# A change to a kernel

A Trainium2 kernel in raw Bass. Each change is traced through the code before it is run; then its result is given, and at the end why.

## The inputs

From the reference program:

~~~python
D_MODEL = 1024
BATCH = 1
SEQ = 256
DEPTH = 2
GRID_W = 64
CTX_LEN = 256
N_MIXERS = 3
HEAD_DIM = 64
ROPE_BASE = 10000.0
ROPE_PAIRS_PER_AXIS = HEAD_DIM // 4
Q_BLOCK = 128
NORM_EPS = 1e-6
NEG_INF = -1e30
DIFF_HEADS = D_MODEL // (2 * HEAD_DIM)
NA_HEADS = D_MODEL // HEAD_DIM
NA_KH_MAX = 8
NA_KW = 16
SWA_HEADS = D_MODEL // HEAD_DIM
SWA_KV_HEADS = SWA_HEADS // 4
SWA_WINDOW = 128
D_FF = 2816
CONV_W = 3
N_LAYERS_A = (DEPTH + N_MIXERS - 1) // N_MIXERS
N_LAYERS_B = (DEPTH + N_MIXERS - 2) // N_MIXERS
N_LAYERS_C = (DEPTH + N_MIXERS - 3) // N_MIXERS
N_BRANCH = 4
BRANCH_WIDTH = D_MODEL // N_BRANCH
NSA_HEADS = BRANCH_WIDTH // HEAD_DIM
NSA_CMP_LEN = 32
NSA_CMP_STRIDE = 16
NSA_CMP_HIDDEN = 2 * HEAD_DIM
NSA_SEL_LEN = 64
NSA_N_SEL = 16
NSA_WINDOW = 512
NSA_FORCE_BONUS = 1.0e4
POOL_WINDOWS = (2, 4, 8, 16)
POOL_GROUP = BRANCH_WIDTH // len(POOL_WINDOWS)
CONV_WIDTH = 3
FOX_HEADS = BRANCH_WIDTH // HEAD_DIM
ROPE_THETA = 500000.0
ROPE_DIM = HEAD_DIM // 4
def setup_inputs(seed=0):
    out = dict(first_inputs(seed))
    for name, value in second_inputs(seed + 1).items():
        if name != "x":
            out[name + "_2"] = value
    return out
def setup_inputs(seed=0):
    import zlib
    import numpy as np
    out = dict(_drawn_inputs(seed))
    spreads = {}
    factors = {'cmp_pos_2': 4.752, 'cmp_b1_2': 23.454, 'cmp_b2_2': 8.0}
    for name, (base, spread) in spreads.items():
        noise = np.random.default_rng([zlib.crc32(name.encode()), seed]).standard_normal(out[name].shape)
        drawn = base * np.exp(spread * noise) if base else spread * noise
        out[name] = __import__('jax').numpy.asarray(drawn.astype(out[name].dtype))
    for name, factor in factors.items():
        out[name] = (out[name] * factor).astype(out[name].dtype)
    return out
~~~

## The kernel

This version passes the check below. Parts that the changes do not touch are left out, as marked.

~~~python
from contextlib import ExitStack
import concourse.bass as bass
import numpy as np
from concourse import mybir
F32 = mybir.dt.float32
F32R = mybir.dt.float32r
U32 = mybir.dt.uint32
ALU = mybir.AluOpType
ACT = mybir.ActivationFunctionType
AX = mybir.AxisListType.X
P = 128
D = 1024
DT = 8
FF = 2816
FT = 22
HALF_FT = 11
# ... lines 17 to 53 left out
SM, NSM = small_plan()
# ... lines 55 to 89 left out
    for names, ps in ((("c2", "s2"), t.astype(f)), (("cmpc", "cmps"), (np.arange(16) * 16 + 31).astype(f))):
# ... lines 91 to 117 left out
    def add(key, pool_every=1, run=True):
# ... lines 119 to 161 left out
        for key, ks in at.items():
# ... lines 163 to 207 left out
        return 8, 144
    return 8, 256
def unit_products(key):
    kind, l = key[0], key[1]
    if kind == "br":
# ... lines 213 to 218 stand in the diff
SHAPE = [unit_shape(k) for k in KEYS]
GEMM_BEFORE = {}
gemm_count = 0
for key_ in RUNS:
    GEMM_BEFORE[key_] = gemm_count
    gemm_count += unit_products(key_)
def product(key, j=0):
    return GEMM_BEFORE[key] + j + 1
def product_end(v):
    return GEMM_BEFORE[KEYS[v]] + unit_products(KEYS[v])
SPLIT_UNITS = [v for v, k_ in enumerate(KEYS) if k_[0] != "ada"]
SPLIT_AT = {v: u for u, v in enumerate(SPLIT_UNITS)}
def lo_plan():
# ... lines 232 to 234 left out
    for v in range(NU):
        if v not in SPLIT_AT:
            value.append(None)
            continue
# ... lines 239 to 247 left out
    ends = (0, (nk + 1) // 2 * n, nk * n)
    return ends[h], ends[h + 1]
NORM_T = {0: 512, 1: 512, 2: 512, 3: 256, 5: 256, 6: 256, 7: 256}
NORM_AT = {n: a for a, n in enumerate(NORM_T)}
PRESUM = {n: 0 if n in (0, 5) else 6 for n in NORM_T}
# ... lines 253 to 264 stand in the diff
def sums_before(n):
    return sum(SUMS[a] for a in NORM_T if a < n)
def presums_before(n):
    return sum(max(PRESUM[a] - 1, 0) for a in NORM_T if a < n)
def split_base(n):
    return DT * sum(SPLIT_HALVES[:SPLIT_NORMS.index(n)])
def bass_two_block_decoder(nc, wstream, first, small, consts, late, rpb, xin, out):
    ctx = ExitStack()
    with ctx:
# ... lines 274 to 277 left out
        SMALL = sb("SMALL", [P, NSM])
        CONST = sb("CONST", [P, NCO])
        X = sb("X", [P, DT, 512])
# ... lines 281 to 283 left out
        NH = sb("NH", [P, DT, 512], F32R)
        NL = sb("NL", [P, DT, 512], F32R)
# ... lines 286 to 291 left out
        STAT = sb("STAT", [P, 12, 20])
# ... lines 293 to 296 left out
        Q, K, V, HH, HL = [None] * 2, [None] * 2, [None] * 2, [None] * 2, [None] * 2
        with ExitStack() as scope:
            Q[0] = sb("Q0", [P, DT, 512], F32, scope)
            K[0] = sb("K0", [P, DT, 512], F32, scope)
# ... lines 301 to 306 left out
        with ExitStack() as scope:
# ... lines 308 to 310 left out
            BI = sb("BI", [P, 2, 2, 16, 64], F32, scope)
# ... lines 312 to 331 left out
        bank = [SC[:, i, :] for i in range(4)]
        bank += [ctx.enter_context(nc.psum_tensor(f"ps{i}", [P, 512], F32))[:, :] for i in range(4, 8)]
        NB, AB = bank[6], bank[7]
        def small_at(name, a, n=1):
            if name in LATE:
                return LATEC[:, LATE[name] + a:LATE[name] + a + n]
            return SMALL[:, SM[name] + a:SM[name] + a + n]
# ... lines 339 to 361 left out
        w_hi, w_lo_v, w_lo_p, gemm = (sem(n) for n in ("w_hi", "w_lo_v", "w_lo_p", "gemm"))
        c_silu, c_zero, lam_v, lam_exp = (sem(n) for n in ("c_silu", "c_zero", "lam_v", "lam_exp"))
        ada_row, ada_fin, ada_par, amod = (sem(n) for n in ("ada_row", "ada_fin", "ada_par", "amod"))
        x_res, x_sq, x_sq_v, sq_acc, sq_sum, g_pair = (
            sem(n) for n in ("x_res", "x_sq", "x_sq_v", "sq_acc", "sq_sum", "g_pair"))
# ... lines 367 to 369 left out
        qk_sb, rot_v, rot_c, v_sb = (sem(n) for n in ("qk_sb", "rot_v", "rot_c", "v_sb"))
        att_qk, att_mask, att_max, att_exp, att_r, att_tr, att_pt, att_pv, att_o = (
# ... lines 372 to 379 left out
        raw_hi, raw_lo, raw_copy, raw_rs, x_gain = (sem(n) for n in ("raw_hi", "raw_lo", "raw_copy", "raw_rs", "x_gain"))
# ... lines 381 to 389 left out
        def load_unit(e, v):
            size = SHAPE[v][0] * SHAPE[v][1]
            if v >= 3 and v - 3 not in SPLIT_AT:
                e.wait_ge(gemm, product(KEYS[v - 3]))
# ... lines 394 to 399 left out
        def split_hi(e, u):
# ... lines 401 to 404 left out
            if u >= 3:
                e.wait_ge(gemm, product_end(SPLIT_UNITS[u - 3]))
            for h in range(2):
                a, z = cut(v, h)
                e.activation(WH[:, u % 3, a:z], RAW[:, v % 3, a:z], ACT.Copy).then_inc(w_hi, 1)
# ... lines 410 to 419 left out
        def weights(key):
            v = UNIT_OF[key]
            nk, n = SHAPE[v]
            view = lambda t: t[:, SPLIT_AT[v] % 3, 0:nk * n].rearrange("p (k n) -> p k n", k=nk)
            return v, view(WH), view(WL)
        def wait_weights(e, v, k):
            nk = SHAPE[v][0]
            for h, first in enumerate((0, (nk + 1) // 2)):
                if k == first:
                    e.wait_ge(w_lo_p if LO_ON_POOL[v][h] else w_lo_v, LO_VALUE[v][h])
        def mm3(e, o, lh, ll, rh, rl, start, stop):
            e.matmul(o, lh, rh, start=start, stop=False)
            e.matmul(o, lh, rl, start=False, stop=False)
            return e.matmul(o, ll, rh, start=False, stop=stop)
# ... lines 434 to 454 left out
        def dve_ada(e, b):
            l, t = b // 3, 16 * (b % 3)
            bias = small_at("adab", 48 * l + t, 16).rearrange("p (j q) -> p j q", j=4).unsqueeze(3)
# ... lines 458 to 494 left out
        def dve_first(e, j):
            bias = SMALL[:, SM["adab"] + j:SM["adab"] + j + 16:8].unsqueeze(2).to_broadcast([P, 2, 2])
# ... lines 497 to 511 left out
        def act_square(e, n, m):
            if n == 0:
                e.wait_ge(d_x[m // 4], 16)
            else:
                e.wait_ge(x_res, x_ready(n, m))
                if m >= 2:
                    wait_sq_taken(e, n, m - 2)
                else:
                    before = [a for a in NORM_T if a < n][-1]
                    if before == 0:
                        e.wait_ge(sq_sum, 1)
                    else:
                        wait_sq_taken(e, before, DT - 2 + m)
            e.activation(sq_tile(n, m), X[:, m, 0:NORM_T[n]], ACT.Square).then_inc(x_sq, 1)
# ... lines 526 to 573 left out
        def dve_double_gain(e):
# ... lines 575 to 580 left out
            e.tensor_tensor(G12[:, :], g, small_at("normg", 0, 8), ALU.mult).then_inc(g_pair, 1)
# ... lines 582 to 630 left out
        def act_norm(e, n, m, free):
            H, base = NORM_T[n] // 256, split_base(n)
            if m == 0 and free:
                e.wait_ge(gemm, free)
# ... lines 635 to 638 left out
            for v, a, z in halves(n):
                e.wait_ge(n_scaled, base + m * H + v + 1)
                if n >= 4:
                    e.activation(NH[:, m, a:z], TMP[:, m % 3, a:z], ACT.Copy).then_inc(n_hi, 1)
                    continue
                e.activation(NH[:, m, a:z], TMP[:, m % 3, a:z], ACT.Identity,
                             bias=norm_shift(n, m, v)).then_inc(n_hi, 1)
                if m % 2:
                    e.wait_ge(n_hi, base + m * H + v + 1)
                    e.activation(TMP[:, m % 3, a:z], TMP[:, m % 3, a:z], ACT.Identity,
                                 bias=norm_shift(n, m, v)).then_inc(n_shift, 1)
# ... lines 650 to 660 left out
        def pool_norm_lo(e, n, m):
            H, base = NORM_T[n] // 256, split_base(n)
            for v, a, z in halves(n):
# ... lines 664 to 666 left out
                e.tensor_tensor(NL[:, m, a:z], TMP[:, m % 3, a:z], NH[:, m, a:z].bitcast(F32),
                                ALU.subtract).then_inc(n_lo_p, 1)
        XH, XL = NH[:, :, 256:512], NL[:, :, 256:512]
        def act_raw_hi(e, l, m):
            e.wait_ge(x_res, x_ready(5 + l, m))
            if l == 0 and m == 0:
                e.wait_ge(g_pair, 4)
            e.activation(XH[:, m, :], X[:, m, 0:256], ACT.Copy, scale=norm_gain(5 + l, m, 0)).then_inc(raw_hi, 1)
        def dve_raw_lo(e, l, m):
            e.wait_ge(raw_hi, 8 * l + m + 1)
            e.scalar_tensor_tensor(out=XL[:, m, :], in0=X[:, m, 0:256], scalar=norm_gain(5 + l, m, 0),
                                   in1=XH[:, m, :].bitcast(F32), op0=ALU.mult, op1=ALU.subtract).then_inc(raw_lo, 1)
# ... lines 679 to 691 left out
        def pe_wide(e, key, outs, T, xh, xl, wait_x, abreast=False):
            v, wh, wl = weights(key)
            nk = SHAPE[v][0]
            if abreast:
                for k in range(nk):
                    wait_weights(e, v, k)
                    wait_x(k)
                    for j, o in enumerate(outs):
                        mm = mm3(e, o, wh[:, k, P * j:P * j + P], wl[:, k, P * j:P * j + P], xh[:, k, 0:T],
                                 xl[:, k, 0:T], k == 0, k == nk - 1)
                        if k == nk - 1:
                            mm.then_inc(gemm, 1)
                return
            for j, o in enumerate(outs):
                for k in range(nk):
                    if j == 0:
                        wait_weights(e, v, k)
# ... lines 709 to 715 stand in the diff
            for k in ks:
                wait_weights(e, v, k)
                wait_x(e, k)
                for j, o in enumerate(outs):
                    mm = mm3(e, o[:, :], wh[:, k, P * j:P * j + P], wl[:, k, P * j:P * j + P], NH[:, k, :], NL[:, k, :],
                             k == 0, k == DT - 1)
                    if k == DT - 1:
                        mm.then_inc(gemm, 1)
        def pe_tiles(e, key, b, js, ks, xh, xl, wait_x):
            v, wh, wl = weights(key)
            for k in ks:
                wait_weights(e, v, k)
                wait_x(k)
                for j in js:
                    o = b[:, 256 * j:256 * j + 256]
                    w = slice(P * j, P * j + P)
                    e.matmul(o, wh[:, k, w], xh[:, k, 0:256], start=k == 0 and j == 0, stop=False, skip_group_check=True)
                    e.matmul(o, wh[:, k, w], xl[:, k, 0:256], start=False, stop=False, skip_group_check=True)
                    mm = e.matmul(o, wl[:, k, w], xh[:, k, 0:256], start=False, stop=k == DT - 1, skip_group_check=True)
            return mm
        def pe_halves(e, key, b, wait_x):
            pe_tiles(e, key, b, (0, 1), range(DT), NH, NL, wait_x).then_inc(gemm, 1)
        def pe_tall(e, key, banks_, n, wait_x):
            v, wh, wl = weights(key)
            for q in range(2 * len(banks_)):
                o = banks_[q // 2][:, 256 * (q % 2):256 * (q % 2) + n]
                for k in range(8):
# ... lines 743 to 745 left out
                    c = slice(q * P, q * P + P)
                    mm = mm3(e, o, NH[:, k, c], NL[:, k, c], wh[:, k, 0:n], wl[:, k, 0:n], k == 0, k == 7)
                if q % 2 == 1:
                    mm.then_inc(gemm, 1)
        def nothing(k):
# ... lines 751 to 759 left out
        def pe_qkv(e, l):
            n = 2 * l
            late_ada = iter(range(DT))
            for u, i in enumerate(QKV_ORDER[l]):
                b = qk_slot(u)
                if l == 0 and u < 3:
                    continue
                if u >= 3:
                    e.wait_ge(qk_sb, qk_outputs_before(l, u - 2))
                if l == 1:
                    for k in QKV_ADA.get(("qkv", 1, i), ()):
# ... lines 771 to 774 left out
                wait_x = (lambda k: pe_wait_norm(e, n, k)) if u == 0 else nothing
                if l == 1 and i < 4:
                    pe_wide(e, ("qkv", l, i), [bank[b][:, 0:256], bank[b][:, 256:512]], 256, NH, NL, wait_x)
                else:
                    pe_wide(e, ("qkv", l, i), [bank[b][:, :], bank[b + 1][:, :]], 512, NH, NL, wait_x, u == 0)
                if l == 0:
                    for _ in range((0, 0, 0, 2, 2, 2, 1, 1)[i]):
                        pe_ada(e, 1, next(late_ada))
            for i in range(4):
                b = qk_slot(8 + i)
                if l == 0 and i == 1:
# ... lines 786 to 793 stand in the diff
                key = ("qkv", l, i)
                split_hi(e, ahead(key))
                b, isq = qk_slot(u), i < 4
                dst, scale = (Q[l], 0.125) if isq else (K[l], 1.0)
                if l == 1 and isq:
                    e.wait_ge(gemm, product(key))
                    e.activation(dst[:, 2 * i:2 * i + 2, :], pair(bank[b]), ACT.Copy, scale=scale).then_inc(qk_sb, 1)
                else:
                    for j in range(2):
                        m = 2 * (i % 4) + j
                        o = bank[b + j]
                        e.wait_ge(gemm, product(key, j))
                        if l == 1:
                            e.activation(dst[:, m, :], o[:, :], ACT.Copy, scale=scale).then_inc(qk_sb, 1)
                            if (u, j) == (3, 1):
                                load_bias(e, 1)
                            continue
                        n = 2 * u + j
                        e.activation(dst[:, m, 256:512], o[:, 256:512], ACT.Copy, scale=scale).then_inc(qk_sb, 1)
# ... lines 813 to 815 left out
                        e.activation(TMP[:, n % 4, 0:256], o[:, 0:256], ACT.Copy, scale=scale).then_inc(qk_sb, 1)
                if l == 0 and i == 7:
                    act_ada_row(e, 1)
                if l == 1 and u == 4:
                    act_ada_row(e, 5)
            for i in range(4):
# ... lines 822 to 827 stand in the diff
                if l == 1 and i == 2:
                    e.activation(STAT[:, 11, 16:17], ONE, ACT.Exp)
                if l == 0 or i < 3:
                    split_hi(e, ahead(key))
        def dve_qkv(e, l):
            for u, i in enumerate(QKV_ORDER[l]):
                split_lo(e, ahead(("qkv", l, i)), False)
                dst = Q[0] if i < 4 else K[0]
                for j in range(2 if l == 0 else 0):
                    n, m = 2 * u + j, 2 * (i % 4) + j
                    a, s = TMP[:, n % 4, 0:256], TMP[:, n % 4, 256:512]
                    e.wait_ge(qk_sb, 2 * n + 2)
# ... lines 840 to 848 left out
            for i in range(3 if l else 4):
                split_lo(e, ahead(("qkv", l, 8 + i)), False)
        def pool_qkv(e, l):
            for u, i in enumerate(QKV_ORDER[l]):
                split_lo(e, ahead(("qkv", l, i)), True)
                dst = Q[0] if i < 4 else K[0]
                for j in range(2 if l == 0 else 0):
                    n, m = 2 * u + j, 2 * (i % 4) + j
                    e.wait_ge(qk_sb, 2 * n + 2)
                    e.tensor_tensor(dst[:, m, 0:256], TMP[:, n % 4, 0:256], const_at("c1", 0, 256),
                                    ALU.mult).then_inc(rot_c, 1)
            if l == 1:
                pool_bias(e, 1, 0)
                pool_bias(e, 1, 1)
            for i in range(3 if l else 4):
                split_lo(e, ahead(("qkv", l, 8 + i)), True)
# ... lines 865 to 888 left out
        def pe_diff(e):
            for n in range(DIFF_STEPS):
                for age, j in each_step(n, 10, 32):
# ... lines 892 to 903 left out
                    if age == 4:
# ... lines 905 to 909 left out
                        mm.then_inc(att_tr, 1)
                    if age == 0:
                        if j == 0:
                            e.wait_ge(v_sb, 8)
                        if j % 4 == 0:
                            e.wait_ge(qk_sb, 2 * (8 + h) + 2)
                            e.wait_ge(rot_v, 3 * (8 + h) + 3)
                        if j >= 2:
                            e.wait_ge(att_exp, 2 * (j - 1))
                        for i in range(2):
                            ps = slice(64 * i, 64 * i + 64)
                            e.matmul(bank[2 * (j % 2) + i][:, 0:nk], Q[0][ps, h, qt * P:qt * P + P], K[0][ps, h, k0:512],
                                     start=True, stop=True).then_inc(att_qk, 1)
# ... lines 923 to 926 left out
                if 33 <= n < 37:
                    if n == 33:
                        e.wait_ge(att_exp, 62)
                    pe_abreast(e, ("wo", 0, 0), [bank[0], bank[1]], (n - 33,), pe_wait_heads)
        def act_diff(e):
            e.wait_ge(rot_c, 16)
            for n in range(DIFF_STEPS):
                for age, j in each_step(n, 11, 32):
                    h, qt, k0, nk = diff_job(j)
                    if age == 11 and qt == 3:
                        e.wait_ge(o_tr, h + 1)
                        if h == 0:
                            e.wait_ge(gemm, product(("qkv", 0, 11), 1))
                            e.wait_ge(lam_v, 7)
                        e.activation(NH[:, h, :], AB[:, :], ACT.Copy, scale=LAMV[:, 1:2]).then_inc(o_hi, 1)
                    if age == 7:
# ... lines 943 to 945 left out
                        e.activation(JUNK[:, :], TMP[:, 7 + h % 2, qt * P:qt * P + P], ACT.Square,
                                     accum_out=STAT[:, 8 + h % 2, qt:qt + 1]).then_inc(o_sq, 1)
                    if age == 4:
                        e.wait_ge(att_tr, j + 1)
                        if j >= 2:
                            e.wait_ge(att_pv, j - 1)
                        e.activation(TMP[:, j % 2, 0:nk], bank[4][:, 0:nk], ACT.Copy).then_inc(att_pt, 1)
                    if age == 1:
                        if j >= 3:
                            wait_mix(e, j - 3)
                        if j >= 4:
                            e.wait_ge(att_tr, j - 3)
                        e.wait_ge(att_max, j + 1)
                        for i in range(2):
                            e.activation(PP[:, j % 4 if i == 0 else 4 + j % 3, 0:nk], bank[2 * (j % 2) + i][:, 0:nk],
                                         ACT.Exp, bias=STAT[:, j % 8, i:i + 1],
                                         accum_out=STAT[:, j % 8, 2 + i:3 + i]).then_inc(att_exp, 1)
                if n == 10:
                    act_ada_row(e, 2)
        def dve_diff(e):
            for n in range(DIFF_STEPS):
                for age, j in sorted(each_step(n, 11, 32), key=lambda x: (x[0] != 6, x[0])):
                    h, qt, k0, nk = diff_job(j)
                    S = lambda a, z: STAT[:, j % 8, a:z]
                    T = lambda a, z: STAT[:, 8 + h % 2, a:z]
                    if age == 1:
                        e.wait_ge(att_qk, 2 * j + 2)
                        e.tensor_reduce(S(0, 2), SC[:, 2 * (j % 2):2 * (j % 2) + 2, 0:nk], AX, ALU.max,
                                        negate=True).then_inc(att_max, 1)
                    if age == 3:
                        e.wait_ge(att_exp, 2 * j + 2)
# ... lines 977 to 990 left out
                    if age == 8 and qt == 3:
                        e.wait_ge(o_sq, 4 * h + 4)
                        e.tensor_scalar(T(8, 12), T(0, 4), 1.0 / P, EPS, ALU.mult, ALU.add).then_inc(o_ms, 1)
# ... lines 994 to 1000 left out
        def pool_diff(e):
            for n in range(DIFF_STEPS):
                for age, j in each_step(n, 11, 32):
                    h, qt, k0, nk = diff_job(j)
                    if age == 3 and j in POOL_MIX:
                        p0, p1 = PP[:, j % 4, 0:nk], PP[:, 4 + j % 3, 0:nk]
                        e.wait_ge(att_r, 2 * j + 2)
                        e.tensor_tensor(p1, p1, STAT[:, j % 8, 6:7].to_broadcast([P, nk]), ALU.mult).then_inc(mix_p, 1)
                        e.wait_ge(mix_p, 2 * POOL_MIX.index(j) + 1)
                        e.tensor_tensor(p0, p0, p1, ALU.add).then_inc(mix_p, 1)
                    if age == 8 and qt == 3:
                        e.wait_ge(o_ms, h + 1)
                        e.tensor_tensor(STAT[:, 8 + h % 2, 16:20], STAT[:, 8 + h % 2, 8:12], MHALF.to_broadcast([P, 4]),
                                        ALU.pow).then_inc(o_rs, 1)
                    if age == 9 and qt == 3:
                        e.wait_ge(o_rs, h + 1)
                        o4 = TMP[:, 7 + h % 2, :].rearrange("p (q w) -> p q w", q=4)
                        e.tensor_tensor(o4, o4, STAT[:, 8 + h % 2, 16:20].unsqueeze(2).to_broadcast([P, 4, P]),
                                        ALU.mult).then_inc(o_norm, 1)
        QK1, EXP1, R1, PV1, PT1, TR1, MAX1, SC1, OL1 = 64, 64, 64, 32, 32, 32, 32, 24, 8
        NA_STEPS = 22
        def na_pair(p):
            return p // 2, p % 2
        def na_p(p, e2):
            return (PA if p % 4 < 2 else TMP)[:, 2 * (p % 2) + e2, :]
        def na_pt(p, e2):
            return TMP[:, 4 + 2 * (p % 2) + e2, :]
# ... lines 1028 to 1035 left out
                p0 = 64 * (r % 2)
                e.dma_start(BR[p0:p0 + 64, r // 2, :, :], src).then_inc(d_bias, 16)
        def pool_bias(e, ch, qt):
            rev = bass.AP(BR[:, :, :, :].tensor, 1024 * qt + 63, [[2048, P], [64, 16], [-1, 64]])
            e.wait_ge(d_bias, 64 * (ch + 1))
            if ch >= 2:
# ... lines 1042 to 1053 stand in the diff
                            c = slice(k * P, k * P + P)
                            mm = e.transpose(bank[4 + e2][:, c], na_p(p, e2)[:, c], IDENT)
                        mm.then_inc(att_tr, 1)
                p = n - 5
                if 0 <= p < 16:
                    m, qt = na_pair(p)
                    e.wait_ge(att_pt, PT1 + 2 * p + 2)
                    if p >= 2:
                        e.wait_ge(o_lo, OL1 + p - 1)
                    for k in range(4):
                        for e2 in range(2):
                            c = (2 * m + e2) * 64
                            mm = e.matmul(na_out(p)[64 * e2:64 * e2 + 64, :], V[1][:, k, c:c + 64],
# ... lines 1067 to 1083 stand in the diff
                    split_hi(e, SPLIT_AT[UNIT_OF["wo", 1, 1]])
                p = n - 4
                if 0 <= p < 16:
                    for e2 in range(2):
                        e.wait_ge(att_tr, TR1 + 2 * p + e2 + 1)
                        if p >= 2:
                            e.wait_ge(att_pv, PV1 + p - 1)
                        e.activation(na_pt(p, e2), bank[4 + e2][:, :], ACT.Copy).then_inc(att_pt, 1)
                p = n - 6
                if 0 <= p < 16:
                    m, qt = na_pair(p)
                    e.wait_ge(att_pv, PV1 + p + 1)
                    if p == 0:
# ... lines 1097 to 1109 stand in the diff
                if 0 <= p < 16:
                    m, qt = na_pair(p)
                    ch = m // 2
                    e.wait_ge(bias_sb, 2 * ch + 2)
                    for e2 in range(2):
                        b, r = bank[2 * (p % 2) + e2], 4 * ((2 * m + e2) % 4)
                        bias = BI[:, ch % 2, qt, r:r + 4, :].rearrange("p r c -> p (r c)")
                        e.wait_ge(att_qk, QK1 + 2 * p + e2 + 1)
                        e.tensor_tensor(b[:, 0:256], b[:, 0:256], bias, ALU.add).then_inc(att_mask, 1)
                        e.wait_ge(att_mask, 2 * p + e2 + 1)
                        e.tensor_reduce(STAT[:, p % 8, e2:e2 + 1], b[:, :], AX, ALU.max, negate=True).then_inc(att_max, 1)
                p = n - 2
                if 0 <= p < 16:
                    e.wait_ge(att_exp, EXP1 + 2 * p + 2)
                    e.reciprocal(STAT[:, p % 8, 4:6], STAT[:, p % 8, 2:4]).then_inc(att_r, 1)
                p = n - 6
                if 0 <= p < 16:
                    m, qt = na_pair(p)
                    c = slice(qt * P, qt * P + P)
                    e.wait_ge(o_hi, OL1 + p + 1)
                    e.tensor_tensor(NL[:, m, c], na_out(p), NH[:, m, c].bitcast(F32), ALU.subtract).then_inc(o_lo, 1)
                if n == 18:
                    split_lo(e, SPLIT_AT[UNIT_OF["wo", 1, 1]], False)
        def pool_na(e):
            for n in range(NA_STEPS):
                p = n - 2
                if 0 <= p < 16:
                    e.wait_ge(att_r, R1 + p + 1)
# ... lines 1138 to 1145 stand in the diff
            e.wait_ge(o_lo, k + 1)
        def pe_wait_pairs(e, k):
            e.wait_ge(o_lo, OL1 + 2 * k + 2)
        def pe_wo(e, l):
            T, n = (512, 1) if l == 0 else (256, 3)
            for i in range(4):
                wait_x = (pe_wait_heads if l == 0 else lambda k: pe_wait_pairs(e, k)) if i == 0 else nothing
                if l == 0:
                    b = qk_slot(i)
                    if i == 3:
                        e.wait_ge(x_res, x_ready(1, 1))
                    if i == 0:
                        pe_abreast(e, ("wo", l, i), [bank[b], bank[b + 1]], range(4, DT), wait_x)
# ... lines 1159 to 1165 stand in the diff
            if l == 0:
                pe_ada(e, 3, 0)
            pe_sums(e, n, 6)
            if l == 0:
                pe_ada(e, 3, 1)
# ... lines 1171 to 1173 left out
        def act_wo(e, l):
            n = 1 + 2 * l
            for i in range(4):
                if l or i < 3:
                    split_hi(e, ahead(("wo", l, i)))
                act_square(e, n, 2 * i)
                act_square(e, n, 2 * i + 1)
        def dve_residual(e, l, p, m, T, o):
            for v in range(T // 256):
                c = slice(256 * v, 256 * v + 256)
                e.scalar_tensor_tensor(out=X[:, m, c], in0=o[:, c], scalar=ada_param(l, p, m, v), in1=X[:, m, c],
                                       op0=ALU.mult, op1=ALU.add).then_inc(x_res, 1)
        def dve_wo(e, l):
            T = 512 if l == 0 else 256
            for i in range(4):
                if l or i < 3:
                    split_lo(e, ahead(("wo", l, i)), False)
                if i == 0:
                    e.wait_ge(ada_par, ada_done(l, 2))
                for j in range(2):
                    if l == 0:
# ... lines 1195 to 1202 stand in the diff
                    pool_presum(e, n, m)
        def pool_wo(e, l):
            for i in range(4):
                if l or i < 3:
                    split_lo(e, ahead(("wo", l, i)), True)
# ... lines 1208 to 1219 left out
        def pe_ffn(e, l):
            T, ring = (512, 3) if l == 0 else (256, 6)
            for c, js in chunks(l):
                for jj, j in enumerate(js):
# ... lines 1224 to 1226 left out
                    elif c == 1:
                        e.wait_ge(x_res, 16 + 4 * jj + 8)
                    wait_x = (lambda k: pe_wait_norm(e, 1 + 2 * l, k)) if j == 0 else nothing
                    outs = [b[:, :] for b in up_banks(l, jj)]
                    if l == 0 and c == 0:
                        for k in UP_ADA.get(("up", 0, jj), ()):
# ... lines 1233 to 1238 left out
                    if l == 1 and j == 0:
                        pe_halves(e, ("up", l, j), bank[0], wait_x)
                    else:
                        pe_wide(e, ("up", l, j), outs, T, NH, NL, wait_x, j == 0)
                pe_down(e, l, c)
        def pe_down(e, l, c):
            T, nj, U0 = (512, HALF_FT, HALF_FT * c) if l == 0 else (256, FT, 22)
            for m in range(DT):
# ... lines 1247 to 1252 left out
                if m >= 6:
                    if l == 1:
                        e.wait_ge(x_res, x_ready(5, m - 6))
                    elif c == 1:
                        e.wait_ge(x_res, x_ready(2, m - 6))
                    else:
                        e.wait_ge(x_res, 16 + 2 * (m - 6) + 2)
                for half in range(nj // HALF_FT):
                    v, wh, wl = weights(("down", l, c if l == 0 else half, m))
# ... lines 1262 to 1268 left out
                    mm.then_inc(gemm, 1)
# ... lines 1270 to 1276 left out
        def act_gate(e, l, U):
# ... lines 1278 to 1281 left out
            if l == 0:
                e.wait_ge(up_mul, U + 1)
                if U >= HALF_FT:
                    e.wait_ge(gemm, product(("down", 0, 0, 7)))
                e.activation(HH[0][:, jj, :], acc_tile(l, U, 0), ACT.Copy).then_inc(h_hi, 1)
        def act_ffn(e, l):
            for c, js in chunks(l):
                for jj, j in enumerate(js):
# ... lines 1290 to 1293 left out
                    for s in range(2):
                        col = 44 * l + j + FT * s
                        e.wait_ge(gemm, product(key, s) if l == 0 else product(key))
                        if U >= 3:
                            e.wait_ge(h_lo, U - 2)
                        e.activation(acc_tile(l, U, s), up_banks(l, jj)[s][:, :], ACT.Identity,
                                     scale=small_at("fconv", (3 * l + 1) * 44 + j + FT * s),
                                     bias=small_at("fconvb", col)).then_inc(up_aff, 1)
# ... lines 1302 to 1320 left out
        def dve_ffn(e, l):
            T = 512 if l == 0 else 256
            for c, js in chunks(l):
# ... lines 1324 to 1341 left out
                for m in range(DT):
# ... lines 1343 to 1347 left out
                    e.wait_ge(gemm, product(key))
# ... lines 1349 to 1490 left out
        def act_plain(e, l, name, dst, scale=1.0):
# ... lines 1492 to 1518 left out
        def act_head(e, l):
# ... lines 1520 to 1538 left out
            for a in range(3):
                e.activation(CMIX[a], CUM, ACT.Identity, scale=const_at("rows", 3 * a),
                             bias=const_at("rows", 3 * a + 2)).then_inc(fx_a, 1)
            act_plain(e, l, "vf", VF[:, :, :])
        def dve_head(e, l):
# ... lines 1544 to 1547 left out
            for kind in range(2):
                for par in range(2):
                    ps = slice(64 * par, 64 * par + 64)
# ... lines 1551 to 1604 left out
        def pe_compress_up(e, l):
            e.wait_ge(flat_lo, 3 * l + 3)
            e.wait_ge(x_res, X_BASE[6 + l])
            for kind in range(2):
                v, wh, wl = weights(("cmp", l, kind))
# ... lines 1610 to 1650 left out
        def dve_compress_down(e, l):
# ... lines 1652 to 1662 left out
            for h in range(4):
                ps = slice(32 * h, 32 * h + 15)
# ... lines 1665 to 1684 left out
        def pe_causal_qk(e, l, i):
# ... lines 1686 to 1694 left out
            for n, h in enumerate(HEADS if qt == 0 else (0, 1, 2, 3)):
                ps = slice(64 * (h % 2), 64 * (h % 2) + 64)
# ... lines 1697 to 1736 left out
        def act_causal_exp(e, l, i):
# ... lines 1738 to 1741 left out
            for g in range(4 // per):
                e.wait_ge(att_max, MAX_BASE + g0 + g + 1)
                for a in range(per):
                    h = HEADS[g * per + a]
                    e.activation(TMP[:, p_tiles(qt)[g], a * nk:a * nk + nk],
                                 causal_banks(qt)[g][:, a * nk:a * nk + nk], ACT.Exp, bias=STAT[:, i, h:h + 1],
                                 accum_out=STAT[:, i, 4 + h:5 + h]).then_inc(att_exp, 1)
# ... lines 1749 to 1806 left out
        def pe_cmp_qk(e, l, qt):
# ... lines 1808 to 1811 left out
            for h in (0, 2, 1, 3):
                ps = slice(64 * (h % 2), 64 * (h % 2) + 64)
# ... lines 1814 to 1913 left out
        def dve_pool_sums(e, l):
            w4, w8, c = PW[:, 0, :], PW[:, 1, :], 11 * l
            ps = slice(64, 128)
# ... lines 1917 to 1924 left out
        def dve_pool_means(e, l):
            w8, c = PW[:, 1, :], 11 * l
            ps, lo = slice(64, 128), slice(0, 64)
# ... lines 1928 to 1961 left out
        def dve_conv_u(e, l):
            e.wait_ge(sb_copy, copied(l, "conv_x"))
            e.wait_ge(gemm, product(unit_key(l, "conv_c")))
# ... lines 1965 to 1985 left out
        def act_merge(e, l, n, j):
# ... lines 1987 to 1989 left out
            e.activation(M[:, n % 2, 2 * j:2 * j + 2, :], pair(ring_bank(f"m{n}{j}")), ACT.Tanh,
                         scale=0.5).then_inc(m_tanh, 1)
# ... lines 1992 to 2017 left out
        def pe_branch(e, l, n):
            i = MERGE_ORDER[n]
            v, wh, wl = weights(branch_key(l, n))
            e.wait_ge(z_lo, z_value(l, i))
            if n == 0:
                e.wait_ge(att_o, O_BASE + 8 * l + 8)
                e.wait_ge(att_exp, EXP_BASE + 24 * l + 24)
                e.wait_ge(att_pt, TR_BASE + 11 * l + 11)
            for mp in range(4):
# ... lines 2027 to 2037 left out
                mm.then_inc(gemm, 1)
# ... lines 2039 to 2045 left out
        def act_split_sum(e, l, mp):
            if mp == 0:
                e.wait_ge(gemm, product(unit_key(l, "m33")))
            e.wait_ge(acc_v, 4 * l + mp + 1)
            e.activation(NH[:, 2 * mp:2 * mp + 2, 0:256], acc_pair(mp), ACT.Copy).then_inc(acc_hi, 1)
# ... lines 2051 to 2055 left out
        def dve_branch(e, l, n):
            if n < 3:
                split_lo(e, ahead(branch_key(l, n)), False)
            for mp in range(4):
                v = 16 * l + 4 * n + mp + 1
                msl, b, x = M[:, n % 2, 2 * mp:2 * mp + 2, :], pair(bank[3 + mp]), wide2(TMP[:, XT[mp], :])
                e.wait_ge(gemm, product(branch_key(l, n), mp))
                e.wait_ge(m_tanh, v)
                if n == 0:
                    e.scalar_tensor_tensor(out=acc_pair(mp), in0=msl, scalar=1.0, in1=b, op0=ALU.add,
                                           op1=ALU.mult).then_inc(br_v, 1)
                    continue
# ... lines 2068 to 2091 left out
        def pe_out(e, l):
# ... lines 2093 to 2095 left out
                    mp = k // 2
                    e.wait_ge(acc_lo_p if mp < 2 else acc_lo_v, 2 * l + mp % 2 + 1)
            for i in range(4):
                b = bank[i % 2]
                if i < 2:
# ... lines 2101 to 2107 stand in the diff
            if l == 1:
                pe_sums(e, n, 6)
                pe_sums(e, n, 7)
# ... lines 2111 to 2127 stand in the diff
                                       op1=ALU.add).then_inc(x_res, 1)
# ... lines 2129 to 2137 stand in the diff
                pool_presum_pair(e, 6 + l, i)
        def pe_layer(e, l):
            pe_head(e, l)
            pe_compress_up(e, l)
            pe_gates(e, l, 1)
            pe_compress_sum(e, l)
# ... lines 2144 to 2327 left out
        def pe_piece(e, u, k):
            v, wh, wl = weights(("qkv", 0, u))
            wait_weights(e, v, k)
            pe_wait_norm(e, 0, k)
            for j in range(2):
                mm = mm3(e, bank[qk_slot(u) + j][:, :], wh[:, k, P * j:P * j + P], wl[:, k, P * j:P * j + P],
                         NH[:, k, :], NL[:, k, :], k == 0, k == DT - 1)
                if k == DT - 1:
                    mm.then_inc(gemm, 1)
# ... lines 2337 to 2349 left out
        def act_start(e):
# ... lines 2351 to 2354 left out
            e.activation(CB[:, :, 0:2].rearrange("p k v -> p v k"),
                         small_at("c", 0, 16).rearrange("p (v k) -> p v k", v=2), ACT.Silu).then_inc(c_silu, 1)
            e.wait_ge(lam_v, 4)
            e.activation(LAMV[:, 4:6], LAMV[:, 2:4], ACT.Exp).then_inc(lam_exp, 1)
# ... lines 2359 to 2364 left out
        def dve_start(e):
# ... lines 2366 to 2393 left out
            e.tensor_scalar(LAMV[:, 1:2], small_at("subln", 0), 1.0 - LAM_INIT, None, ALU.mult).then_inc(lam_v, 1)
        def pool_start(e):
            pool_rsqrt(e, 0)
            split_lo(e, 0, True)
            pool_norm_lo(e, 0, 1)
            split_lo(e, 1, True)
            pool_norm_lo(e, 0, 3)
# ... lines 2401 to 2408 stand in the diff
            act_norm_all(e, n)
        def act_norm_all(e, n):
            for m in range(DT):
                act_norm(e, n, m, NORM_FREE[n])
        def dve_finish(e, n):
# ... lines 2414 to 2420 left out
        def _(e):
            for a in range(2):
                e.dma_start(X[:, 4 * a:4 * a + 4, :], xin[:, 4 * a:4 * a + 4, :]).then_inc(d_x[a], 16)
# ... lines 2424 to 2434 left out
            for v in range(3, NU):
                load_unit(e, v)
                if KEYS[v] == ("wo", 1, 3):
                    load_bias(e, 2)
                    load_bias(e, 3)
            for a in range(4):
                e.wait_ge(x_res, X_BASE[8] + a + 1)
                e.dma_start(out[:, 2 * a:2 * a + 2, :], X[:, 2 * a:2 * a + 2, 0:256]).then_inc(d_out, 16)
            e.wait_ge(d_out, 64)
        @block.scalar
        def _(e):
# ... lines 2446 to 2452 left out
            e.wait_ge(gemm, product(("down", 0, 1, 7)))
# ... lines 2454 to 2539 left out
    for n, key in enumerate(KEYS):
# ... lines 2541 to 2635 left out
~~~

## The check

Each version is built for the chip and then run in the instruction-level simulator with its race detector on. The run must end, and the outputs must be finite and agree with the reference within bounds. A version can fail by a data race, a semaphore race, a deadlock, NaN or inf, wrong values, a read of memory that it has not written, or a refusal by the build. The simulator fills memory that was never written with NaN and refuses most reads of bytes that still belong to an earlier tile. The race detector takes semaphore waits and drains, with what follows from them, as order. Queue order serves between TensorE's matmuls and transposes, except in the row-tile case below; on another engine it does not order a compute instruction's write after an earlier compute instruction's read, whatever the distance. It also counts as data races, when nothing orders them, two engines on one PSUM bank and 32-partition quadrant, reads included; two matmuls from different row tiles of one tiling mode into one bank and quadrant; and two Pool instructions in which different Q7 cores both read or both write the same 16 partitions, the cores being counted from each operand's start partition. A wait on an engine's compute instruction covers its earlier compute instructions. Most reads of SBUF or PSUM bytes last written under another tensor's name are refused, padding included.

## Change 1, to the kernel above

~~~diff
--- before.py
+++ after.py
@@ -213,6 +213,8 @@
         return 4
     if kind == "qkv":
         return 1 if l == 1 and key[2] < 4 else 2
+    if key in (("wo", 1, 3), ("out", 0, 3), ("out", 1, 3)):
+        return 2
     if kind in ("wo", "up"):
         return 2 if l == 0 else 1
     return 1
@@ -253,12 +255,12 @@
 SUMS = {n: 1 if n == 0 else DT - PRESUM[n] + (1 if PRESUM[n] else 0) for n in NORM_T}
 SPLIT_NORMS = (0, 1, 2, 3, 5, 6)
 SPLIT_HALVES = (2, 2, 2, 1, 1, 1)
-X_BASE = (None, 0, 32, 48, None, 56, 72, 76, 80)
+X_BASE = (None, 0, 32, 48, None, 56, 72, 77, 82)
 def x_ready(n, m):
     if n in (1, 2):
         return X_BASE[n] + 2 * m + 2
     if n in (6, 7):
-        return X_BASE[n] + m // 2 + 1
+        return X_BASE[n] + (m // 2 + 1 if m < 7 else 5)
     return X_BASE[n] + m + 1
 def sq_ready(n, m):
     return m // 2 + 1 if n == 0 else 4 + 8 * (NORM_AT[n] - 1) + m + 1
@@ -709,7 +711,7 @@
                         wait_x(k)
                     mm = mm3(e, o, wh[:, k, P * j:P * j + P], wl[:, k, P * j:P * j + P], xh[:, k, 0:T],
                              xl[:, k, 0:T], k == 0, k == nk - 1)
-                if T == 512 or j == 1:
+                if j == 1 or unit_products(key) == 2:
                     mm.then_inc(gemm, 1)
         def pe_abreast(e, key, outs, ks, wait_x):
             v, wh, wl = weights(key)
@@ -786,8 +788,11 @@
                     pe_ada_turn(e, 1)
                 if i < 3:
                     e.wait_ge(qk_sb, qk_outputs_before(l, 8 + i - 2))
+                elif l == 0:
+                    e.wait_ge(v_sb, 2)
                 else:
-                    e.wait_ge(v_sb, 8 * l + 2)
+                    pe_last_values(e)
+                    continue
                 pe_tall(e, ("qkv", l, 8 + i), [bank[b], bank[b + 1]], 256, nothing)
         def act_qkv(e, l):
             for u, i in enumerate(QKV_ORDER[l]):
@@ -822,6 +827,8 @@
                 key = ("qkv", l, 8 + i)
                 b = qk_slot(8 + i)
                 for q in range(2):
+                    if l == 1 and i == 3:
+                        act_na_exp(e, q)
                     e.wait_ge(gemm, product(key, q))
                     e.activation(V[l][:, 2 * q:2 * q + 2, 256 * i:256 * i + 256], pair(bank[b + q]),
                                  ACT.Copy).then_inc(v_sb, 1)
@@ -1042,12 +1049,42 @@
                 e.wait_ge(att_mask, 8 * (ch - 1))
             e.tensor_tensor(BI[:, ch % 2, qt, :, :], rev, const_at("mna", 0, 64).unsqueeze(1).to_broadcast([P, 16, 64]),
                             ALU.add).then_inc(bias_sb, 1)
+        def pe_na_qk(e, p):
+            m, qt = na_pair(p)
+            if p == 0:
+                e.wait_ge(v_sb, 12)
+                e.wait_ge(qk_sb, 44)
+            elif p == 1:
+                e.wait_ge(v_sb, 14)
+            else:
+                e.wait_ge(att_exp, EXP1 + 2 * p - 2)
+            for e2 in range(2):
+                ps = slice(64 * e2, 64 * e2 + 64)
+                e.matmul(bank[2 * (p % 2) + e2][:, :], Q[1][ps, m, qt * P:qt * P + P], K[1][ps, m, :], start=True,
+                         stop=True).then_inc(att_qk, 1)
+        def pe_last_values(e):
+            key = ("qkv", 1, 11)
+            v, wh, wl = weights(key)
+            for q in range(4):
+                pe_na_qk(e, q)
+                if q == 0:
+                    e.wait_ge(v_sb, 10)
+                o = bank[4 + q // 2][:, 256 * (q % 2):256 * (q % 2) + 256]
+                c = slice(q * P, q * P + P)
+                for k in range(8):
+                    if q == 0:
+                        wait_weights(e, v, k)
+                    mm = mm3(e, o, NH[:, k, c], NL[:, k, c], wh[:, k, :], wl[:, k, :], k == 0, k == 7)
+                if q % 2 == 1:
+                    mm.then_inc(gemm, 1)
         def pe_na(e):
             for n in range(NA_STEPS):
                 p = n - 4
                 if 0 <= p < 16:
                     for e2 in range(2):
                         e.wait_ge(mix_p, SC1 + 2 * p + e2 + 1)
+                        if p == 0:
+                            e.wait_ge(v_sb, 15 + e2)
                         if p:
                             e.wait_ge(att_pt, PT1 + 2 * p + e2 - 1)
                         for k in range(4):
@@ -1067,17 +1104,21 @@
                                           na_pt(p, e2)[:, k * P:k * P + P], start=k == 0, stop=k == 3)
                     mm.then_inc(att_pv, 1)
                 p = n
-                if p < 16:
-                    m, qt = na_pair(p)
-                    if p == 0:
-                        e.wait_ge(v_sb, 16)
-                        e.wait_ge(qk_sb, 44)
-                    if p >= 2:
-                        e.wait_ge(att_exp, EXP1 + 2 * p - 2)
-                    for e2 in range(2):
-                        ps = slice(64 * e2, 64 * e2 + 64)
-                        e.matmul(bank[2 * (p % 2) + e2][:, :], Q[1][ps, m, qt * P:qt * P + P], K[1][ps, m, :], start=True,
-                                 stop=True).then_inc(att_qk, 1)
+                if 4 <= p < 16:
+                    pe_na_qk(e, p)
+                if n in NA_FILL:
+                    if n == 17:
+                        e.wait_ge(att_exp, EXP1 + 30)
+                    pe_tiles(e, ("wo", 1, 0), bank[0], (0, 1), NA_FILL[n], NH, NL, lambda k: pe_wait_pairs(e, k))
+        NA_FILL = {17: (0, 1), 18: (2, 3), 19: (4,), 20: (5,)}
+        def act_na_exp(e, p):
+            m, qt = na_pair(p)
+            if p >= 4:
+                e.wait_ge(att_tr, TR1 + 2 * p - 6)
+            for e2 in range(2):
+                e.wait_ge(att_max, MAX1 + 2 * p + e2 + 1)
+                e.activation(na_p(p, e2), bank[2 * (p % 2) + e2][:, :], ACT.Exp, bias=STAT[:, p % 8, e2:e2 + 1],
+                             accum_out=STAT[:, p % 8, 2 + e2:3 + e2]).then_inc(att_exp, 1)
         def act_na(e):
             for n in range(NA_STEPS):
                 if n == 17:
@@ -1097,13 +1138,8 @@
                         e.wait_ge(gemm, product(("qkv", 1, 11), 1))
                     e.activation(NH[:, m, qt * P:qt * P + P], na_out(p), ACT.Copy).then_inc(o_hi, 1)
                 p = n - 1
-                if 0 <= p < 16:
-                    if p >= 4:
-                        e.wait_ge(att_tr, TR1 + 2 * p - 6)
-                    for e2 in range(2):
-                        e.wait_ge(att_max, MAX1 + 2 * p + e2 + 1)
-                        e.activation(na_p(p, e2), bank[2 * (p % 2) + e2][:, :], ACT.Exp, bias=STAT[:, p % 8, e2:e2 + 1],
-                                     accum_out=STAT[:, p % 8, 2 + e2:3 + e2]).then_inc(att_exp, 1)
+                if 2 <= p < 16:
+                    act_na_exp(e, p)
         def dve_na(e):
             for n in range(NA_STEPS):
                 p = n - 1
@@ -1138,8 +1174,8 @@
                     for e2 in range(2):
                         e.tensor_tensor(na_p(p, e2), na_p(p, e2), STAT[:, p % 8, 4 + e2:5 + e2].to_broadcast([P, 512]),
                                         ALU.mult).then_inc(mix_p, 1)
-                if n in (4, 5, 8, 9):
-                    pool_bias(e, 2 if n < 8 else 3, n % 4)
+                if n in (4, 5, 10, 11):
+                    pool_bias(e, 2 if n < 8 else 3, n % 2)
         def pe_wait_heads(e, k):
             if k == 6:
                 pe_out_turn(e, 7)
@@ -1159,7 +1195,15 @@
                     else:
                         pe_wide(e, ("wo", l, i), [bank[b][:, :], bank[b + 1][:, :]], 512, NH, NL, nothing)
                 else:
-                    pe_halves(e, ("wo", l, i), bank[i], wait_x)
+                    if i == 0:
+                        pe_tiles(e, ("wo", 1, 1), bank[1], (0, 1), range(6), NH, NL, wait_x)
+                        pe_tiles(e, ("wo", 1, 0), bank[0], (0, 1), (6, 7), NH, NL, wait_x).then_inc(gemm, 1)
+                    elif i == 1:
+                        pe_tiles(e, ("wo", 1, 1), bank[1], (0, 1), (6, 7), NH, NL, nothing).then_inc(gemm, 1)
+                    elif i == 2:
+                        pe_halves(e, ("wo", 1, 2), bank[2], nothing)
+                    else:
+                        pe_wide(e, ("wo", 1, 3), [bank[3][:, 0:256], bank[4][:, 0:256]], 256, NH, NL, nothing)
                 for m in range(2 * i - 2, 2 * i):
                     if m >= 0:
                         pe_sums(e, n, m)
@@ -1195,8 +1239,8 @@
                         e.wait_ge(gemm, product(("wo", l, i), j))
                         dve_residual(e, l, 2, 2 * i + j, T, bank[qk_slot(i) + j])
                     else:
-                        e.wait_ge(gemm, product(("wo", l, i)))
-                        dve_residual(e, l, 2, 2 * i + j, T, bank[i][:, 256 * j:256 * j + 256])
+                        e.wait_ge(gemm, product(("wo", l, i), j if i == 3 else 0))
+                        dve_residual(e, l, 2, 2 * i + j, T, bank[3 + j] if i == 3 else bank[i][:, 256 * j:256 * j + 256])
         def pool_presum_pair(e, n, i):
             for m in (2 * i, 2 * i + 1):
                 if 1 <= m < PRESUM[n]:
@@ -2101,7 +2145,10 @@
                     e.wait_ge(m_tanh, 16 * l + 15 + i)
                 else:
                     e.wait_ge(x_res, X_BASE[n] + i - 1)
-                pe_halves(e, ("out", l, i), b, wait_x if i == 0 else nothing)
+                if i < 3:
+                    pe_halves(e, ("out", l, i), b, wait_x if i == 0 else nothing)
+                else:
+                    pe_wide(e, ("out", l, i), [b[:, 0:256], bank[2][:, 0:256]], 256, NH, NL, nothing)
                 if i:
                     pe_sums(e, n, 2 * i - 2)
                     pe_sums(e, n, 2 * i - 1)
@@ -2111,17 +2158,29 @@
         def act_out(e, l):
             for i in range(4):
                 split_hi(e, ahead(("out", l, i)))
-                for m in (2 * i, 2 * i + 1):
-                    act_square(e, 6 + l, m)
-                for m in (2 * i, 2 * i + 1):
-                    if l == 0:
-                        act_raw_hi(e, 1, m)
-                    else:
-                        e.activation(X[:, m, 0:256], X[:, m, 0:256], ACT.Copy,
-                                     scale=small_at("fng", m)).then_inc(x_gain, 1)
+                ms = (2 * i, 2 * i + 1)
+                for group in [ms] if i < 3 else [(m,) for m in ms]:
+                    for m in group:
+                        act_square(e, 6 + l, m)
+                    for m in group:
+                        if l == 0:
+                            act_raw_hi(e, 1, m)
+                        else:
+                            e.activation(X[:, m, 0:256], X[:, m, 0:256], ACT.Copy,
+                                         scale=small_at("fng", m)).then_inc(x_gain, 1)
         def dve_out(e, l):
             for i in range(4):
                 split_lo(e, ahead(("out", l, i)), False)
+                if i == 3:
+                    for m in (6, 7):
+                        x = X[:, m, 0:256]
+                        e.wait_ge(gemm, product(("out", l, i), m - 6))
+                        e.scalar_tensor_tensor(out=x, in0=bank[m - 5][:, 0:256], scalar=0.5, in1=x, op0=ALU.mult,
+                                               op1=ALU.add).then_inc(x_res, 1)
+                        if l == 0:
+                            for a in (4, 5) if m == 6 else (6, 7):
+                                dve_raw_lo(e, 1, a)
+                    continue
                 x = X[:, 2 * i:2 * i + 2, 0:256]
                 e.wait_ge(gemm, product(("out", l, i)))
                 e.scalar_tensor_tensor(out=x, in0=pair(bank[i % 2]), scalar=0.5, in1=x, op0=ALU.mult,
@@ -2129,9 +2188,6 @@
                 if l == 0 and i:
                     dve_raw_lo(e, 1, 2 * i - 2)
                     dve_raw_lo(e, 1, 2 * i - 1)
-            if l == 0:
-                dve_raw_lo(e, 1, 6)
-                dve_raw_lo(e, 1, 7)
         def pool_out(e, l):
             for i in range(4):
                 split_lo(e, ahead(("out", l, i)), True)
@@ -2401,8 +2457,8 @@
             split_lo(e, 2, True)
             pool_norm_lo(e, 0, 5)
             pool_norm_lo(e, 0, 7)
-        NORM_FREE = {0: 0, 1: product(("wo", 0, 3), 1), 2: product(("up", 0, 21), 1), 3: product(("wo", 1, 3)),
-                     5: product(("up", 1, 21)), 6: product(("out", 0, 3))}
+        NORM_FREE = {0: 0, 1: product(("wo", 0, 3), 1), 2: product(("up", 0, 21), 1), 3: product(("wo", 1, 3), 1),
+                     5: product(("up", 1, 21)), 6: product(("out", 0, 3), 1)}
         def pe_finish(e, n):
             pe_rs_rows(e, n)
         def act_finish(e, n):
~~~

### Trace

1. Hunks in order.
- `unit_products`: two gemm counts for `("wo",1,3)`, `("out",0,3)`, `("out",1,3)`.
- `X_BASE`/`x_ready`: five `x_res` counts per out pass.
- `pe_wide`: increment condition.
- `pe_qkv`: the last V unit of l=1 goes to `pe_last_values`, which mixes neighbourhood QK pairs 0..3 (banks 0-3) with values (banks 4, 5).
- `act_qkv`: `act_na_exp` for pairs 0, 1 before the V copies.
- `pe_na`: QK only from p=4, a `v_sb` wait before the first transposes, and `NA_FILL` products into bank 0. `act_na`: exps from p=2.
- `pool_na`: bias steps move. `pe_wo`/`dve_wo`: tiles into banks 0, 1, 2, the last unit into banks 3, 4.
- Out pass: unit 3 into banks 1, 2, with ACT and DVE per tile. `NORM_FREE`: product index 1.

2. Gemm counting. `if j == 1 or unit_products(key) == 2`: for T=512 callers qkv l=0, qkv l=1 i>=4, wo 0 and up 0, the unit has 2 products, so both j increment. For qkv l=1 i<4 and up 1 only j=1 does. The three special keys use `pe_wide` at T=256 and increment twice, matching the table. `product_end` follows the same function, and `NORM_FREE` names index 1 for both changed norms.

3. `x_res`. In out l=0, i=0..2 give 73, 74, 75; m=6 gives 76; m=7 gives 77. `x_ready(6,6)` = 72+4 = 76 and `x_ready(6,7)` = 77. The next base is 77, then 82. `pe_out` waits X_BASE+1 at i=2 and +2 at i=3; the latter means DVE has read bank 1 of i=1. `pe_compress_up` for l=1 waits 77, the full set. Counts agree.

4. Banks at the end of qkv 1. The three-deep waits imply slots 4, 0, 2, 4 for units 8..11, though `qk_slot` is left out. Pair 0 writes banks 0, 1 and waits `v_sb` 12 (8+4, units 8 and 9 copied). Pair 1 writes banks 2, 3 and waits 14, covering unit 10. Values write `bank[4 + q // 2]` after `v_sb` 10; ACT reads `pair(bank[b + q])`, the same banks if b=4. `qk_sb` 44 = 32+4+8, so Q[1] and K[1] are complete.

5. Does the mixed sequence deadlock? PE: qk0, v0, qk1, v1 (gemm), qk2 waits EXP1+2, v2, qk3 waits EXP1+4, v3 (gemm). ACT: exp 0, V copy on product 0, exp 1, V copy on product 1. Exp 1 needs qk1 and DVE's max; product 1 needs qk3, which needs exp 1, earlier on ACT. DVE leaves `dve_qkv` after weight splits and does max 0 at n=1, and max 1 before reciprocal 0 at n=2. It has bias chunk 0 from `pool_bias`. No cycle.

6. First steps of `pe_na`. n=4: the transposes of pair 0 into bank 4 wait `v_sb` 15, and into bank 5 wait 16: the two V copies reading those banks. Later V[1] reads stand behind 16. qk4 waits EXP1+6, the exp of pair 2 that read banks 0, 1. ACT resumes at n=3 with pair 2; pair 4 waits TR1+2, produced at PE n=4 before qk4. Middle p=8 waits EXP1+14; last p=15 waits EXP1+28, releasing banks 2, 3 from pair 13.

7. P tiles. Early exps write `PA` only (p%4<2), and `STAT` rows 0 and 1. Who used PA's bytes before is in left-out allocation lines and cannot be settled.

8. Fill. Bank 0 last held pair 14; `att_exp` EXP1+30 is pairs 0..14, so banks 0 and 1 are both drained. k=0,1 at n=17 need `o_lo` through pair 3; k=2,3 through 7; k=4 at n=19 through 9; k=5 at n=20 through 11. PV has been issued through 12 at n=17 and 15 at n=20, so no cycle. First_mm occurs only at k=0, j=0; the Trainium skill's PSUM page says later columns with clear bits are overwritten, so two column groups in one bank work. Interleaved work uses other banks; bits survive until k=6,7.

9. wo 1. Bank 1 takes k 0..5 of unit 1 before unit 0 finishes. Are its weights available? The ACT split is inside `act_na` and the DVE one at n=18, before `act_wo`; its WH slot frees on qkv 10 by the three-unit rule. The split of wo 3 waits for wo 0, whose gemm needs nothing from wo 3. Increment order is unit 0, then 1. Bank 2 comes after `pe_wait_pairs` k=7, `o_lo` OL1+16: all exps and transposes consumed, so banks 2, 3, 4 are free. DVE reads `bank[3 + j]`, columns 0:256, as written.

10. Bias. n=4,5 give ch 2, qt 0,1; n=10,11 give ch 3, qt 0,1 by `n % 2`. Chunk 3 waits `att_mask` 16, reached at DVE n=8, and is wanted for p=12 at DVE n=13; Pool n=11 needs only reciprocal 9. No cycle.

11. Out. Unit 3 writes banks 1 and 2. `m_tanh` 16*l+16 at i=1 covers all merge tanhs, so those readers of banks 0 and 1 are past. DVE reads `bank[m - 5]` = 1, 2 on products 0, 1. DVE raw_lo 4,5 come after m=6; raw_lo 6,7 after m=7, and ACT's raw_hi 7 waits 77, already issued by DVE. No cycle. Could the next head write bank 2 at k=0 while DVE reads it for m=7? The ring and head lines are left out; open.

12. ACT for l=1, i=3: Square reads X[m], and the next instruction is Copy writing X[m], with no wait on `x_sq`. Is this read-then-write unordered? By the stated detector rule queue order does not serve, and no printed line closes it. Distance is said not to matter, and the earlier form squared 6 and 7, then copied 6 and 7 with equally no wait between square 7 and copy 7. So the hunk introduces no new kind of pair, only shortens the distance. It stays an unclosed suspicion; `act_norm` does wait on `n_hi` before a similar overwrite of TMP.

13. Weighing: counts, banks and cycles all close on printed lines. The riskiest new access is the transposes into banks 4 and 5 beside the late V copies, closed by `e.wait_ge(v_sb, 15 + e2)`. What remains is a possible race: the adjacent Square and Copy on X (step 12), or bank 2 against the next head (step 11). Neither is shown to be newly fatal, so a pass is the likelier forecast, with a data race as the alternative.

Verdict before the run: it passes the check (chance of passing: 66 in 100).

### Result

The version passed the check. It also gave the right result on a Trainium2 chip.

## Why change 1 passed

A near version failed with a data race:

~~~text
PsumBankConflict: PSUM bank conflict (core 0): Activation READ(ps5) and the earlier PE WRITE(ps5) both use PSUM bank 5, partitions 0-31, and nothing orders them: the earlier instruction is PE instruction #3924 and engine Activation is only synchronized with PE instructions through #3916.
Prior Instruction I-11472 :  PE Matmult out=[dt.float32@ps5_set+384:[[512, 128], [1, 128]]] in=[dt.float32@CONST_set:[[1083, 128], [1, 128]], dt.float32@PA_set+896:[[2048, 128], [1, 128]]] start_tensor_calc=True stop_tensor_calc=True is_transpose=True tile_size=(128, 128) tile_position=(0, 0)  update:S[att_tr]++1
[cut]
~~~

From that version to this one:

~~~diff
--- before.py
+++ after.py
@@ -1084,4 +1084,6 @@
                     for e2 in range(2):
                         e.wait_ge(mix_p, SC1 + 2 * p + e2 + 1)
+                        if p == 0:
+                            e.wait_ge(v_sb, 15 + e2)
                         if p:
                             e.wait_ge(att_pt, PT1 + 2 * p + e2 - 1)
@@ -1093,6 +1095,4 @@
                 if 0 <= p < 16:
                     m, qt = na_pair(p)
-                    if p == 0:
-                        e.wait_ge(v_sb, 16)
                     e.wait_ge(att_pt, PT1 + 2 * p + 2)
                     if p >= 2:
~~~

The easiest place to break is the move of pair 0 into the value phase. Banks 4 and 5 hold the last V unit's products until ACT's two copies read them, while pair 0's transposes target `bank[4 + e2]`.

The transposes' older wait, `mix_p`, follows from the exps of pair 0. ACT issues those before the first copy, so it says nothing of the copies. The line that keeps it right is `e.wait_ge(v_sb, 15 + e2)`. `v_sb` is 8 after layer 0 and 14 after units 8 to 10, so 15 is the copy of bank 4 and 16 the copy of bank 5.

The near version had `v_sb, 16` only before pair 0's PV products, after the transposes. Its message names a transpose writing ps5+384 from `PA_set+896`. With a 2048-element row of four 512 slots, that is slot 1, k=3, the e2=1 transpose of pair 0. The Activation read is not printed; it is likely the q=1 V copy.

The deciding rule comes from the message and the PSUM page: two engines on one bank and quadrant need a semaphore order. A late copy would also read probabilities as values. With the wait moved up, PV stays covered, since it is issued after both waits.

The trace in hindsight. Step 6 decided it, giving 15 and 16 as the two V copies of banks 4 and 5, and step 13 ranked that access first.

Step 4 inferred the slots because `qk_slot` is left out; the ps5 message fits b=4 for the last unit. Step 7 (earlier use of the `PA` bytes) and step 11 (the next head on bank 2) rested on left-out lines, and the pass shows the checker finds no fault there.

Step 12's Square then in-place Copy on X still stands in the passing version with no printed wait. The checker accepted it, and the chip run gave right values; which rule or hidden line covers it is not shown.

To carry over. When work that writes a PSUM bank is moved ahead into a phase whose results another engine still copies from that bank, check that the first new write, not only a later consumer, waits for that bank's copy.
